# A change to a kernel

A Trainium2 kernel in Tile. Each change is traced through the code before it is run; then its result is given, and at the end why.

## The inputs

From the reference program:

~~~python
D_MODEL = 1024
BATCH = 1
SEQ = 512
DEPTH = 1
DEC_BATCH = 1
DEC_SEQ = 1024
PAST_LEN = 128
GRID_W = 64
NA_HEADS = 8
NA_HEAD_DIM = D_MODEL // 16
NA_WIDTH = NA_HEADS * NA_HEAD_DIM
NA_KH_MAX = 8
NA_KW = 16
GLA_HEADS = 4
GLA_KEY_WIDTH = D_MODEL // 4
GLA_VAL_WIDTH = D_MODEL // 2
GLA_DK = GLA_KEY_WIDTH // GLA_HEADS
GLA_DV = GLA_VAL_WIDTH // GLA_HEADS
GLA_GATE_RANK = 16
GLA_GATE_NORMALIZER = 16.0
GLA_CHUNK = 16
D_FF = 4 * D_MODEL
RMS_EPS = 1e-6
IN_WIDTHS = (NA_WIDTH, NA_WIDTH, NA_WIDTH, GLA_KEY_WIDTH, GLA_KEY_WIDTH, GLA_VAL_WIDTH, GLA_VAL_WIDTH, GLA_GATE_RANK, GLA_GATE_RANK, D_MODEL, D_MODEL)
D_IN = sum(IN_WIDTHS)
kernel_name = 'hybrid_na_gla_encoder'
_first_inputs = setup_inputs
_narrow_inputs = setup_inputs
~~~

The reference program's inputs, by name, type and shape:

~~~text
x_prompt: float32 [1, 512, 1024]
x_sample: float32 [1, 1024, 1024]
norm_mix_g: float32 [1, 1024]
w_in: float32 [1, 1024, 5152]
b_in: float32 [1, 5152]
na_rpb: float32 [1, 8, 15, 31]
gk_fwd_w: float32 [1, 16, 256]
gk_fwd_b: float32 [1, 256]
gk_bwd_w: float32 [1, 16, 256]
gk_bwd_b: float32 [1, 256]
gla_norm_g: float32 [1, 128]
w_br_na: float32 [1, 512, 1024]
w_br_gla: float32 [1, 512, 1024]
w_out: float32 [1, 1024, 1024]
norm_mlp_g: float32 [1, 1024]
w_up: float32 [1, 1024, 4096]
w_down: float32 [1, 4096, 1024]
norm_final_g: float32 [1024]
~~~

## The kernel

This version passes the check below. Parts that the changes do not touch are left out, as marked.

~~~python
from contextlib import ExitStack
import numpy as np
import concourse.bass as bass
import concourse.tile as tile
from concourse import mybir
from concourse._compat import with_exitstack
F32 = mybir.dt.float32
F32R = mybir.dt.float32r
U8 = mybir.dt.uint8
AF = mybir.ActivationFunctionType
ALU = mybir.AluOpType
PSUM = bass.MemoryType.PSUM
DRAM = bass.MemoryType.DRAM
NT = 1536
# ... lines 15 to 21 left out
class Ring:
    def __init__(self, nc, raw, rawtag, nraw, pool, tag, nslots, items):
        self.nc, self.raw, self.pool, self.items = nc, raw, pool, items
        self.rawtag, self.tag, self.nraw, self.nslots = rawtag, tag, nraw, nslots
        self.loaded, self.parts = [], []
    def load(self):
        i = len(self.loaded)
        t = self.raw.tile([128, 1024], F32, tag=self.rawtag, bufs=self.nraw, name=f"{self.tag}r{i}")
        self.nc.sync.dma_start(t, self.items[i])
        self.loaded.append(t)
    def split(self):
        i = len(self.parts)
        t = self.loaded[i]
        hi = self.pool.tile([128, 1024], F32R, tag=self.tag + "h", bufs=self.nslots, name=f"{self.tag}h{i}")
        lo = self.pool.tile([128, 1024], F32R, tag=self.tag + "l", bufs=self.nslots, name=f"{self.tag}l{i}")
        self.nc.scalar.activation(hi, t, AF.Copy)
        self.nc.vector.tensor_tensor(lo, t, hi.bitcast(F32), op=ALU.subtract)
        self.parts.append((hi, lo))
    def fill(self, live):
        n = len(self.items)
        while True:
            if len(self.loaded) < n and len(self.loaded) - len(self.parts) < self.nraw:
                self.load()
            elif len(self.parts) < len(self.loaded) and len(self.parts) - live < self.nslots:
                self.split()
            else:
                return
    def step(self, live):
        if len(self.parts) < min(len(self.items), live + self.nslots):
            if len(self.loaded) == len(self.parts):
                self.load()
            self.split()
            if len(self.loaded) < len(self.items):
                self.load()
    def get(self, i):
        return self.parts[i]
@with_exitstack
def tile_trunk(ctx: ExitStack, tc: tile.TileContext, d: dict, y: bass.AP):
    nc = tc.nc
    V, A, G, T, SP = nc.vector, nc.scalar, nc.gpsimd, nc.tensor, nc.sync
    dr = ctx.enter_context(tc.tile_pool(name="dr", bufs=1, space=DRAM))
# ... lines 63 to 73 left out
    h_d = dr.tile([NT, 1024], F32, name="h_d")
    t_d = dr.tile([32, 128, 1024], F32, name="t_d")
    def right(name, bufs=1):
        es = ExitStack()
        return es, es.enter_context(tc.tile_pool(name=name, bufs=bufs, side="right"))
    cst = ctx.enter_context(tc.tile_pool(name="cst", bufs=1))
    rnge = ExitStack()
    raw = rnge.enter_context(tc.tile_pool(name="raw", bufs=1))
    rngp = rnge.enter_context(tc.tile_pool(name="rng", bufs=1))
    banks = {}
    def psum_pool(name, **bufs):
        es = ExitStack()
        banks["pool"] = es.enter_context(tc.tile_pool(name=name, bufs=1, space=PSUM))
        banks["bufs"] = bufs
        return es
    uid = [0]
    def ps(tag):
        uid[0] += 1
        return banks["pool"].tile([128, 512], F32, tag=tag, bufs=banks["bufs"][tag], name=f"ps{tag}{uid[0]}")
    ST = {"q0": 0, "q1": 1, "k0": 2, "k1": 3}
    items, where = [], {}
    def add(name, *aps):
        where[name] = len(items)
        items.extend(aps)
    def add_mv(b):
        add(f"mv{b}", d["wmv"][2 * b], d["wmv"][2 * b + 1])
    for n in ("q0", "k0", "q1"):
        add(n, d["wst"][ST[n]])
    add_mv(4)
    add("k1", d["wst"][3])
    add_mv(1)
    add_mv(5)
    add_mv(2)
    add_mv(3)
    for i in range(8):
        add(f"na{i}", d["wst"][4 + i])
    for i in range(16):
        add(f"gate{i}", d["wst"][12 + i])
# ... lines 112 to 121 stand in the diff
        V.tensor_tensor(lo, src, hi.bitcast(F32), op=ALU.subtract)
    ident = cst.tile([128, 128], F32, name="ident")
    nhalf = cst.tile([128, 4], F32, name="nhalf")
    V.memset(nhalf, -0.5)
    one = cst.tile([128, 1], F32, name="one")
    V.memset(one, 1.0)
    epst = cst.tile([128, 1], F32, name="epst")
    V.memset(epst, EPS)
    def rstd_of(ss, n):
        w = ss.shape[1]
        A.activation(ss, ss, AF.Identity, scale=1.0 / n, bias=epst)
        G.tensor_tensor(ss, ss, nhalf[:, :w], op=ALU.pow)
    def norm_a(src, pool, tag, bufs):
        uid[0] += 1
        xn = pool.tile([128, 1024], F32, tag=tag, bufs=bufs, name=f"xn{uid[0]}")
        ss = pool.tile([128, 1], F32, tag="ss", bufs=4, name=f"ss{uid[0]}")
        A.activation(xn, src, AF.Square, accum_out=ss)
        rstd_of(ss, 1024)
        return xn, ss
    def norm_b(src, gb, xs):
        xn, ss = xs
        V.scalar_tensor_tensor(out=xn, in0=src, scalar=ss, in1=gb, op0=ALU.mult, op1=ALU.mult)
        return xn
    def transp_tile(xn, hi, lo, tag):
        for half in range(2):
            pt = ps(tag)
            for k in range(4):
                T.transpose(pt[:, k * 128:(k + 1) * 128], xn[:, (half * 4 + k) * 128:(half * 4 + k + 1) * 128], ident)
            p3 = pt.rearrange("p (k t) -> p k t", k=4)
            h = hi[:, half * 4:half * 4 + 4]
            A.activation(h, p3, AF.Copy)
            V.tensor_tensor(lo[:, half * 4:half * 4 + 4], p3, h.bitcast(F32), op=ALU.subtract)
# ... lines 154 to 163 left out
    def dense_cm(wname, seg, evac):
        s, si = SEGS[seg]
        wi = where[wname]
        def mm():
            if seg == 0:
                ring.fill(wi)
            hi, lo = ring.get(wi)
            p = ps("d")
            xh, xl = u_hi[s], u_lo[s]
            sl = slice(si * 512, si * 512 + 512)
            for k in range(8):
                wh, wl = hi[:, k * 128:(k + 1) * 128], lo[:, k * 128:(k + 1) * 128]
                T.matmul(p, wh, xh[:, k, sl], start=(k == 0), stop=False)
                T.matmul(p, wh, xl[:, k, sl], start=False, stop=False)
# ... lines 178 to 190 left out
    def tm_half(p, b, i, half):
        hi, lo = ring.get(where[f"mv{b}"] + half)
        for kk in range(4):
            k = half * 4 + kk
            xh, xl = tok_ap(u_hi, k, i), tok_ap(u_lo, k, i)
            wh, wl = hi[:, kk * 256:(kk + 1) * 256], lo[:, kk * 256:(kk + 1) * 256]
# ... lines 197 to 200 left out
    def dense_tm(b, i, evac):
        wi = where[f"mv{b}"]
# ... lines 203 to 221 left out
    def out_cm(dst, cb, row, scale=False):
# ... lines 223 to 231 left out
    def out_na(dst, cb, pair, isq):
        def evac(p, seg):
# ... lines 234 to 243 left out
            hi = stg2.tile([128, n, 8, w], F32R, tag="svr", bufs=1, name=f"nh{uid[0]}")
            lo = stg2.tile([128, n, 8, w], F32R, tag="svl", bufs=1, name=f"nl{uid[0]}")
# ... lines 246 to 279 left out
    def run_dense(units, side=None, period=5.2):
# ... lines 281 to 307 left out
        hi = p0.tile([128, 1152], F32R, tag="v0h", bufs=2, name=f"v0h{half}")
        lo = p0.tile([128, 1152], F32R, tag="v0l", bufs=2, name=f"v0l{half}")
# ... lines 310 to 357 left out
        xn = {}
# ... lines 359 to 411 left out
    for _ in ns:
# ... lines 413 to 457 left out
    for _ in gsd:
# ... lines 459 to 466 left out
        def load(i):
            pair, s, si = segs[i]
            n = SEQ_LEN[s] // 128
            w = f"{pair}{s}{si}"
            t0 = SEQ_OFF[s] + si * 512
            r = slice(pair * 128, pair * 128 + 128)
            q = gl.tile([128, 512], F32, tag="q", bufs=2, name=f"q{w}")
            k = gl.tile([128, 512], F32, tag="k", bufs=2, name=f"k{w}")
            Y = gl.tile([128, 1024], F32, tag="Y", bufs=2, name=f"Y{w}")
            SP.dma_start(q, glaq_d[r, t0:t0 + 512])
            SP.dma_start(k, glak_d[r, t0:t0 + 512])
            SP.dma_start(Y[:, :512], la_d[2 + pair][:, t0:t0 + 512])
            SP.dma_start(Y[:, 512:], la_d[pair][:, t0:t0 + 512])
            return q, k, Y
# ... lines 481 to 495 left out
        A.activation(two, ident, AF.Copy, scale=0.0, bias=2.0)
# ... lines 497 to 691 left out
    for n_, dst, cb in (("k1", glak_d, 3),):
# ... lines 693 to 704 left out
    for _ in gs:
        pass
    flush()
    for _ in gs:
# ... lines 709 to 714 left out
    ks, qh, ql, vs = {}, {}, {}, {}
    pt = {}
    for hf in range(2):
# ... lines 718 to 728 left out
        for dct, nm in ((ks, "ks"), (qh, "qh"), (ql, "ql")):
            dct[s] = na.tile([128, n], F32, tag=f"{nm}{s}", name=f"{nm}{s}{h}")
        SP.dma_start(ks[s], nk_d[s][h].rearrange("t d n -> (t d) n"))
        for part, dct in enumerate((qh, ql)):
# ... lines 733 to 755 left out
    def subs(s, it):
# ... lines 757 to 767 left out
        for j in PITEM[it]:
# ... lines 769 to 772 left out
            out.append(dict(q=j * 128, k=(g0, ng, 0, 64), win=tl[:, o:o + ng * 64].rearrange("p (g w) -> p g w", g=ng),
                            bias=btile[s, j].rearrange("p (g w) -> p g w", g=ng),
# ... lines 775 to 778 left out
    def st_a(s, h, it):
        x = Item()
        x.s, x.h, x.it, x.u = s, h, it, f"{s}{h}{it}"
        x.ks, x.qf = ks[s].bitcast(F32R).rearrange("p (g y) -> p g y", g=8), [qh[s].bitcast(F32R), ql[s].bitcast(F32R)]
        x.subs = subs(s, it)
        for b in x.subs:
            p = ps("a")
            g0, ng, o, w = b["k"]
            kk = x.ks[:, g0:g0 + ng, o:o + w]
# ... lines 788 to 802 left out
    def st_c(x):
# ... lines 804 to 809 left out
        hi = na.tile([128, 1024], F32R, tag="pth", bufs=2, name=f"pth{x.u}")
        lo = na.tile([128, 1024], F32R, tag="ptl", bufs=2, name=f"ptl{x.u}")
        for b0 in range(0, len(seq), 4):
            part = seq[b0:b0 + 4]
# ... lines 814 to 816 left out
            wd = len(part) * 128
            sl = slice(b0 * 128, b0 * 128 + wd)
            A.activation(hi[:, sl], p[:, :wd], AF.Copy)
            V.tensor_tensor(lo[:, sl], p[:, :wd], hi[:, sl].bitcast(F32), op=ALU.subtract)
        x.hi, x.lo, x.seq = hi, lo, seq
# ... lines 822 to 832 left out
        for i, (sl, g, o, wd) in enumerate(mv):
# ... lines 834 to 836 left out
    def st_e(x, p, oT):
# ... lines 838 to 840 left out
        if x.s == "S":
            o4 = oT.rearrange("p (r j c) -> p j r c", r=16, j=4, c=16)[:, x.it]
            V.tensor_tensor(o4, p[0:64, :256].rearrange("p (r c) -> p r c", r=16), t.rearrange("p (r c) -> p r c", r=16), op=ALU.add)
        else:
            o4 = oT[:, :512].rearrange("p (r j c) -> p j r c", r=8, j=4, c=16)[:, 0::3] if x.it == 0 else oT[:, :512].rearrange("p (r j c) -> p j r c", r=8, j=4, c=16)[:, 1:3]
            V.tensor_tensor(o4, p[0:64, :256].rearrange("p (j r c) -> p j r c", j=2, r=8), t.rearrange("p (j r c) -> p j r c", j=2, r=8), op=ALU.add)
    def na_all():
# ... lines 848 to 858 left out
        for i in range(len(work) + 3):
            if q3 is not None:
# ... lines 861 to 866 left out
            if q2 is not None:
# ... lines 868 to 874 left out
            if q1 is not None:
# ... lines 876 to 878 left out
            if cur is not None:
# ... lines 880 to 887 left out
                    na_load_v("P", h)
            yield 1
    nag = na_all()
    run_dense(gates[NG:45], nag, 3.47)
    for _ in nag:
        pass
    for _ in nag:
# ... lines 895 to 907 stand in the diff
        def load(e):
# ... lines 909 to 938 stand in the diff
        pass
    flush()
    for _ in pr:
        pass
    xre.close()
# ... lines 944 to 962 stand in the diff
        for b in range(2):
            t = p2.tile([128, GT], F32, tag=("ra", "rb")[b], bufs=3, name=f"sg{g}{i}{b}")
            SP.dma_start(t, gate_d[b * 1024 + i * 128:b * 1024 + (i + 1) * 128, g * GT:(g + 1) * GT])
            sgs[i].append(t)
# ... lines 967 to 974 stand in the diff
        a11, a21, a12, a22 = re[:, :384], re[:, 384:], ro[:, :384], ro[:, 384:]
        s1, s2, s3, s4 = s12[:, :384], s12[:, 384:], s34[:, :384], s34[:, 384:]
        V.tensor_tensor(s1, a21, a22, op=ALU.add)
        V.tensor_tensor(s2, s1, a11, op=ALU.subtract)
        V.tensor_tensor(s3, a11, a21, op=ALU.subtract)
# ... lines 980 to 1006 stand in the diff
        (i, _, _), kh = steps[s]
        j = kh * 8 + jj
# ... lines 1009 to 1066 stand in the diff
                    cs = slice(c * 512, c * 512 + 512) if last else slice(0, 1024)
                    V.scalar_tensor_tensor(out=x[:, cs], in0=h[:, cs], scalar=ss, in1=gf[0][:, cs], op0=ALU.mult, op1=ALU.mult)
# ... lines 1069 to 1076 stand in the diff
            if u < 6 or u in range(8, 20, 2):
                r, x = (0, u) if u < 6 else (1, u // 2 - 4)
                row = x // 3 * GT + r * 384 + x % 3 * 128
                ht = D2[0].tile([128, 1024], F32, name=f"hb{r}{x}")
# ... lines 1081 to 1087 stand in the diff
            s2, t2 = divmod(u + 2, 6)
            if 1 <= t2 < 5:
                for jj in (2 * t2 - 2, 2 * t2 - 1):
                    b_load(s2 + 1, jj)
            ah, al = Ahl.pop(u)
            p = acc[t]
            for jj in range(8):
                bh, bl = Bhl[s, jj]
                T.matmul(p, ah[:, jj], bh, start=(new and jj == 0), stop=False, skip_group_check=True)
                T.matmul(p, ah[:, jj], bl, start=False, stop=False, skip_group_check=True)
                T.matmul(p, al[:, jj], bh, start=False, stop=(kh == 1 and jj == 7), skip_group_check=True)
            a_prep(u + 2)
            if 1 <= t < 5:
                b_prep(s + 1, 2 * t - 2)
                b_prep(s + 1, 2 * t - 1)
            while fo:
                fo.pop()()
            if kh == 1:
                h = hb[rh][t][:, chh * 512:chh * 512 + 512]
                V.tensor_tensor(h, p, h, op=ALU.add)
# ... lines 1108 to 1117 stand in the diff
            while so:
                SP.dma_start(*so.pop(0))
        while fo:
# ... lines 1121 to 1275 stand in the diff
    d = {}
    c = np.ascontiguousarray
    d["x"] = np.concatenate([np.asarray(x_prompt)[0], np.asarray(x_sample)[0]], 0)
    w, b = np.asarray(w_in)[0], np.asarray(b_in)[0]
    naq, nak, nav, gq, gk, gv, gg, lr, gates = 0, 512, 1024, 1536, 1792, 2048, 2560, 3072, 3104
    ar = np.arange(128)
    cols = [gq + ar, gq + 128 + ar, gk + ar, gk + 128 + ar]
    for i in range(4):
# ... lines 1284 to 1286 left out
    def stat(m):
        return m.reshape(-1, 128, m.shape[1]).transpose(1, 0, 2).reshape(128, -1)
    d["wst"] = c(np.stack([stat(w[:, i]) for i in cols]))
    d["bcol"] = c(np.stack([b[i] for i in cols], 1))
    mv = [gv, gv + 256, nav, nav + 256, gg, gg + 256]
    d["wmv"] = c(np.stack([stat(w[h * 512:(h + 1) * 512, m:m + 256]) for m in mv for h in range(2)]))
    v0 = np.concatenate([w[:, gv:gv + 256], w[:, lr:lr + 32]], 1)
    d["wv0"] = c(np.stack([stat(v0[h * 512:(h + 1) * 512]) for h in range(2)]))
    d["lrb"] = c(np.broadcast_to(b[lr:lr + 32], (128, 32)))
    d["brow"] = c(np.stack([np.broadcast_to(b[m:m + 256], (128, 256)) for m in mv]))
# ... lines 1297 to 1303 stand in the diff
    gkm = np.zeros((32, 512), f)
    gkm[:16, :256] = np.asarray(gk_fwd_w)[0]
    gkm[16:, 256:] = np.asarray(gk_bwd_w)[0]
    d["gkw"] = c(np.tile(gkm, (4, 1)))
    gkb = np.concatenate([np.asarray(gk_fwd_b)[0], np.asarray(gk_bwd_b)[0]])
    d["gkb"] = c(gkb.reshape(4, 128).T)
    for n, a in (("gmix", np.asarray(norm_mix_g)[0]), ("gmlp", np.asarray(norm_mlp_g)[0]), ("gfin", np.asarray(norm_final_g))):
        d[n] = c(np.broadcast_to(a, (128, 1024)))
    d["gng"] = c(np.broadcast_to(np.asarray(gla_norm_g)[0], (128, 128)))
    d["ident"] = np.eye(128, dtype=f)
    m = np.zeros((128, 5, 128), f)
    jj, ii = np.meshgrid(ar, ar, indexing="ij")
    for l in range(5):
        m[:, l] = ((jj >> (l + 1)) == (ii >> (l + 1))) & ((jj >> l) != (ii >> l))
# ... lines 1318 to 1320 left out
def _na_bias(rpb):
    tabs = []
    def tab(rows, qr0, j, kr0, nkr):
# ... lines 1324 to 1334 left out
        return np.where(ok[None], rpb[:, dr, dc], np.float32(NEG))
    for j in range(4):
        tabs.append(tab(16, 0, j, 0, 11))
        tabs.append(tab(16, 8, j, 4, 12))
    for j in range(4):
        tabs.append(tab(8, 0, j, 0, 8))
    return np.ascontiguousarray(np.concatenate(tabs, 2).astype(np.float32))
def kernel(**inputs):
# ... lines 1343 to 1347 left out
    for name, a in data.items():
        a = np.ascontiguousarray(a)
        arrays[f"in_{name}_dram"] = a
        aps[name] = nc.dram_tensor(f"in_{name}_dram", a.shape, mybir.dt.from_np(a.dtype), kind="ExternalInput").ap()
# ... lines 1352 to 1358 left out
~~~

## The check

Each version is built for the chip and then run in the instruction-level simulator with its race detector on. The run must end, and the outputs must be finite and agree with the reference within bounds. A version can fail by a data race, a semaphore race, a deadlock, NaN or inf, wrong values, a read of memory that it has not written, or a refusal by the build. The simulator fills memory that was never written with NaN and refuses most reads of bytes that still belong to an earlier tile. Tile gives a tile its slot at its first write; tiles of one tag take their slots in the order in which the code first writes them, while other ready work may be reordered; a deadlock over slots is found when the kernel is built.

## Change 1, to the kernel above

~~~diff
--- before.py
+++ after.py
@@ -112,10 +112,7 @@
     for g in range(2):
         for i in range(8):
             add(f"br{g}.{i}", d["wbr"][i])
-        for i in range(3):
-            add(f"out{g}.{i}", d["wout"][2 * i], d["wout"][2 * i + 1])
-        for i in range(32):
-            add(f"up{g}.{i}", d["wup"][i])
+        add(f"out{g}", *[d["wout"][i] for i in range(8)])
     ring = Ring(nc, raw, "wraw", 2, rngp, "w", 3, items)
     def split_act(hi, lo, src):
         A.activation(hi, src, AF.Copy)
@@ -895,13 +892,16 @@
         pass
     nae.close()
     GT = 768
-    axe, ax = right("ax")
-    x_, h_ = {}, {}
-    def big(pool, tag, nm):
-        return [pool.tile([128, 8, GT], F32R, tag=tag, bufs=2, name=f"{nm}{c}") for c in "hl"]
-    def prep_side(g, pool, tag, xrp, xtag, nb, ahead):
+    Re, R = right("R")
+    x_, m_, h_, st_, c_ = {}, {}, {}, {}, {}
+    def b24(shape, dt, nm):
+        return R.tile([128] + shape, dt, tag="b24", bufs=2, name=nm)
+    def q12(shape, nm):
+        return p2.tile([128] + shape, F32R, tag="q12", bufs=8, name=nm)
+    def halves(nm):
+        return [[q12([4, GT], f"{nm}{c}{e}") for e in range(2)] for c in "hl"]
+    def prep_side(g, xrp, xtag, nb, wd):
         base = g * GT
-        x_[g] = big(pool, tag, f"x{g}")
         xh, xl = x_[g]
         todo = [("g", i) for i in range(6)] + [("n", i) for i in range(8)]
         ld = {}
@@ -909,30 +909,32 @@
             if e >= len(todo):
                 return
             kind, i = todo[e]
-            t = xrp.tile([128, 512 if g == 0 else 1024], F32, tag=xtag, bufs=nb, name=f"xr{g}{e}")[:, :512]
+            t = xrp.tile([128, wd], F32, tag=xtag, bufs=nb, name=f"xr{g}{e}")[:, :512]
             if kind == "n":
                 SP.dma_start(t[:, :384], nao_d[i // 2 * 128:(i // 2 + 1) * 128, base + i % 2 * 384:base + i % 2 * 384 + 384])
             else:
                 SP.dma_start(t, go_d[base + i * 128:base + (i + 1) * 128])
             ld[e] = t
-        for e in range(ahead):
+        for e in range(nb):
             load(e)
         yield 1
         for e, (kind, i) in enumerate(todo):
             t = ld.pop(e)
             if kind == "n":
                 sl = slice(i % 2 * 384, i % 2 * 384 + 384)
-                split_act(xh[:, i // 2, sl], xl[:, i // 2, sl], t[:, :384])
+                split_act(xh[0][:, i // 2, sl], xl[0][:, i // 2, sl], t[:, :384])
             else:
                 p = ps("b")
                 for k in range(4):
                     T.transpose(p[:, k * 128:(k + 1) * 128], t[:, k * 128:(k + 1) * 128], ident)
                 sl = slice(i * 128, (i + 1) * 128)
-                split_act(xh[:, 4:8, sl], xl[:, 4:8, sl], p.rearrange("p (k t) -> p k t", k=4))
-            load(e + ahead)
+                split_act(xh[1][:, :, sl], xl[1][:, :, sl], p.rearrange("p (k t) -> p k t", k=4))
+            load(e + nb)
             yield 1
+    x0 = [b24([8, GT], F32R, f"x0{c}") for c in "hl"]
+    x_[0] = [[t[:, 0:4], t[:, 4:8]] for t in x0]
     xre, xr = right("xr")
-    pr = prep_side(0, ax, "actA", xr, "xr", 6, 6)
+    pr = prep_side(0, xr, "xr", 4, 512)
     next(pr)
     run_dense(gates[45:], pr, 1.0)
     for _ in pr:
@@ -944,19 +946,8 @@
     ph1.close()
     p2e = ExitStack()
     p2 = p2e.enter_context(tc.tile_pool(name="p2", bufs=1))
-    wde, wd = right("wd")
-    dn = Ring(nc, wd, "draw", 1, wd, "dn", 2, [a for _ in range(2) for a in [d["wout"][6], d["wout"][7]]])
-    dn.load()
-    def load_h(g):
-        h_[g] = []
-        for t in range(6):
-            x = p2.tile([128, 1024], F32, tag=f"h{t}", name=f"h{g}{t}")
-            SP.dma_start(x, d["x"][g * GT + t * 128:g * GT + (t + 1) * 128])
-            h_[g].append(x)
-    def load_g(pool, nm, g):
-        t = pool.tile([128, 1024], F32, tag="gn", name=f"{nm}{g}")
-        SP.dma_start(t, d[nm])
-        return t
+    def tmp(nm):
+        return R.tile([128, 1024], F32, tag="tmp", bufs=2, name=nm)
     sgs = {}
     def sg_load(g, i):
         sgs[i] = []
@@ -967,8 +958,158 @@
     def sg_act(i):
         for t in sgs[i]:
             A.activation(t, t, AF.Sigmoid)
+    def br(g, hook):
+        m_[g] = halves(f"m{g}")
+        mh, ml = m_[g]
+        xh, xl = x_[g]
+        late = []
+        for i in range(8):
+            wi = where[f"br{g}.{i}"]
+            ring.fill(wi)
+            if i + 2 < 8:
+                sg_load(g, i + 2)
+            if i + 1 < 8:
+                sg_act(i + 1)
+            sg = sgs.pop(i)
+            wh, wl = ring.get(wi)
+            for hf in range(2):
+                sl = slice(hf * 384, hf * 384 + 384)
+                for b in (1, 0):
+                    p = ps(("da", "cb")[hf][b])
+                    for k in range(4):
+                        e = b * 4 + k
+                        es = slice(e * 128, e * 128 + 128)
+                        T.matmul(p[:, :384], wh[:, es], xh[b][:, k, sl], start=(k == 0), stop=False)
+                        T.matmul(p[:, :384], wh[:, es], xl[b][:, k, sl], start=False, stop=False)
+                        T.matmul(p[:, :384], wl[:, es], xh[b][:, k, sl], start=False, stop=(k == 3))
+                    if hf and not b and i == 6:
+                        ring.fill(wi + 1)
+                    V.tensor_tensor(sg[b][:, sl], p[:, :384], sg[b][:, sl], op=ALU.mult)
+                V.tensor_tensor(sg[0][:, sl], sg[0][:, sl], sg[1][:, sl], op=ALU.add)
+                mo = mh[i // 4][:, i % 4, sl]
+                A.activation(mo, sg[0][:, sl], AF.Copy)
+                if late:
+                    late.pop()()
+                late.append(lambda o=ml[i // 4][:, i % 4, sl], a=sg[0][:, sl], b=mo: V.tensor_tensor(o, a, b.bitcast(F32), op=ALU.subtract))
+                if i == 7:
+                    late.pop()()
+            hook(i)
+    ssa, ssb = {}, {}
+    def load_h(g):
+        h_[g] = b24([6, 1024], F32, f"h{g}")
+        for t in range(6):
+            SP.dma_start(h_[g][:, t], d["x"][g * GT + t * 128:g * GT + (t + 1) * 128])
+    def square(g, t, half):
+        s = p2.tile([128, 1], F32, name=f"ss{g}{t}{half}")
+        junk = p2.tile([128, GT], F32, tag="ra", bufs=3, name=f"jk{g}{t}{half}")
+        A.activation(junk[:, :512], h_[g][:, t, half * 512:half * 512 + 512], AF.Square, accum_out=s)
+        if half == 0:
+            A.activation(s, s, AF.Identity, scale=1.0 / 1024, bias=epst)
+            ssa[g, t] = s
+        else:
+            A.activation(s, s, AF.Identity, scale=1.0 / 1024, bias=ssa[g, t])
+            G.tensor_tensor(s, s, nhalf[:, :1], op=ALU.pow)
+            ssb[g, t] = s
+    def norm_h(g, t):
+        h = h_[g][:, t]
+        V.scalar_tensor_tensor(out=h, in0=h, scalar=ssb[g, t], in1=gm, op0=ALU.mult, op1=ALU.mult)
+    def trans_h(g, t):
+        for half in range(2):
+            pt = ps("d")
+            for k in range(4):
+                T.transpose(pt[:, k * 128:(k + 1) * 128], h_[g][:, t, (half * 4 + k) * 128:(half * 4 + k + 1) * 128], ident)
+            A.activation(st_[g][:, t // 3 * 2 + half, :, t % 3 * 128:t % 3 * 128 + 128], pt.rearrange("p (k t) -> p k t", k=4), AF.Copy)
+    def h_out(g, t):
+        SP.dma_start(h_d[g * GT + t * 128:g * GT + (t + 1) * 128], h_[g][:, t])
+    def wout(g, hook):
+        mh, ml = m_[g]
+        for n in range(2):
+            for kq in range(4):
+                wi = where[f"out{g}"] + n * 4 + kq
+                ring.fill(wi)
+                if kq == 0:
+                    acc = [ps("aabbcc"[t]) for t in range(6)]
+                wh, wl = ring.get(wi)
+                for t in range(6):
+                    sl = slice(t * 128, t * 128 + 128)
+                    for kk in range(2):
+                        k = kq * 2 + kk
+                        es = slice(kk * 512, kk * 512 + 512)
+                        a, b = mh[k // 4][:, k % 4, sl], ml[k // 4][:, k % 4, sl]
+                        T.matmul(acc[t], a, wh[:, es], start=(k == 0), stop=False, skip_group_check=True)
+                        T.matmul(acc[t], a, wl[:, es], start=False, stop=False, skip_group_check=True)
+                        T.matmul(acc[t], b, wh[:, es], start=False, stop=(k == 7), skip_group_check=True)
+                    if kq == 3:
+                        hs = h_[g][:, t, n * 512:n * 512 + 512]
+                        V.tensor_tensor(hs, acc[t], hs, op=ALU.add)
+                hook(n * 4 + kq)
     LEFT = ("11", "12", "22", "s1", "s2", "s3", "s4")
     Ad = {(i, kh, g): dr.tile([3, 128, 8, 128], F32, name=f"ad{i}{kh}{g}") for i in LEFT for kh in range(2) for g in range(2)}
+    def t_load(j, x=None):
+        if x is None:
+            x = [tmp(f"tq{j}{e}") for e in range(2)]
+        for e in range(2):
+            SP.dma_start(x[e], d["wdn"][2 * j + e])
+        return x
+    def t_sums(j, x):
+        b11, b12, b21, b22 = x[0][:, :512], x[0][:, 512:], x[1][:, :512], x[1][:, 512:]
+        V.tensor_tensor(b11, b12, b11, op=ALU.subtract)
+        V.tensor_tensor(b12, b22, b12, op=ALU.subtract)
+        V.tensor_tensor(b22, b22, b11, op=ALU.subtract)
+        V.tensor_tensor(b21, b21, b22, op=ALU.subtract)
+        for e in range(2):
+            SP.dma_start(t_d[2 * j + e], x[e])
+    tq = {}
+    BANK = (0, 1, 0, 2, 0, 1, 0)
+    def part(g, i, src, e):
+        if e == 0:
+            c_[g, i] = q12([2, 4, 384], f"c{g}{i}")
+        c, ks = c_[g, i], slice(2 * e, 2 * e + 2)
+        A.activation(c[:, 0, ks], src, AF.Copy)
+        V.tensor_tensor(c[:, 1, ks], src, c[:, 0, ks].bitcast(F32), op=ALU.subtract)
+    def factors(g, s1, s4):
+        q = [[st_[g][:, x, 2 * e:2 * e + 2] for e in range(2)] for x in range(4)]
+        sub = lambda o, a, b: V.tensor_tensor(o, a, b, op=ALU.subtract)
+        out = {}
+        for e in range(2):
+            out["p1", e] = lambda e=e: part(g, 0, q[0][e], e)
+            out["s1", e] = lambda e=e: V.tensor_tensor(s1[e], q[2][e], q[3][e], op=ALU.add)
+            out["p5", e] = lambda e=e: part(g, 1, s1[e], e)
+            out["s3", e] = lambda e=e: sub(q[2][e], q[0][e], q[2][e])
+            out["s2", e] = lambda e=e: sub(q[0][e], s1[e], q[0][e])
+            out["p6", e] = lambda e=e: part(g, 2, q[0][e], e)
+            out["p2", e] = lambda e=e: part(g, 3, q[1][e], e)
+            out["s4", e] = lambda e=e: sub(s4[e] if s4 else q[1][e], q[1][e], q[0][e])
+            out["p7", e] = lambda e=e: part(g, 4, q[2][e], e)
+            out["p3", e] = lambda e=e: part(g, 5, s4[e] if s4 else q[1][e], e)
+            out["p4", e] = lambda e=e: part(g, 6, q[3][e], e)
+        return out
+    uraw, uhl, utile = {}, {}, [None]
+    def u_load(p):
+        if p < 32:
+            x = [raw.tile([128, 1024], F32, tag="wraw", bufs=2, name=f"ux{p}{e}") if p % 2 == 0 else tmp(f"ux{p}{e}") for e in range(2)]
+            for e in range(2):
+                SP.dma_start(x[e], d["wup"][p % 16 * 2 + e])
+            uraw[p] = x
+    def u_prep(n):
+        if n >= 224:
+            return
+        p, i = divmod(n, 7)
+        x = uraw[p]
+        b11, b21, b12, b22 = x[0][:, :512], x[0][:, 512:], x[1][:, :512], x[1][:, 512:]
+        src = (b11, b11, b11, b21, b12, b22, b21)[i]
+        op = {1: (b11, b12, b11), 2: (b11, b22, b11), 4: (b12, b22, b12), 6: (b21, b21, b11)}.get(i)
+        if op:
+            V.tensor_tensor(*op, op=ALU.subtract)
+        if n % 2 == 0:
+            utile[0] = [rngp.tile([128, 1024], F32R, tag=f"w{c}", bufs=3, name=f"uw{c}{n}") for c in "hl"]
+        sl = slice(n % 2 * 512, n % 2 * 512 + 512)
+        hi, lo = utile[0][0][:, sl], utile[0][1][:, sl]
+        split_act(hi, lo, src)
+        uhl[n] = hi, lo
+        if i == 6:
+            uraw.pop(p)
+            u_load(p + 2)
     def left_factors(g, j, re, ro):
         s12 = p2.tile([128, GT], F32, tag="ra", bufs=3, name=f"s12{g}{j}")
         s34 = p2.tile([128, GT], F32, tag="rb", bufs=3, name=f"s34{g}{j}")
@@ -980,27 +1121,86 @@
         V.tensor_tensor(s4, a12, s2, op=ALU.subtract)
         for i, x in zip(LEFT, (a11, a12, a22, s1, s2, s3, s4)):
             SP.dma_start(Ad[i, j // 8, g][:, :, j % 8].rearrange("t p c -> p t c"), x.rearrange("p (t c) -> p t c", t=3))
+    def up_all(side):
+        tail = [None]
+        for n in range(224):
+            p, i = divmod(n, 7)
+            g, j = divmod(p, 16)
+            if i == 0:
+                bank = {}
+                sc = p2.tile([128, GT], F32, tag="ra", bufs=3, name=f"sc{p}")
+                sd = p2.tile([128, GT], F32, tag="rb", bufs=3, name=f"sd{p}")
+            b = BANK[i]
+            new = b not in bank
+            if new:
+                bank[b] = ps("abc"[b])[:, :384]
+            wh, wl = uhl.pop(n)
+            c = c_[g, i]
+            for k in range(4):
+                es = slice(k * 128, k * 128 + 128)
+                T.matmul(bank[b], wh[:, es], c[:, 0, k], start=(new and k == 0), stop=False, skip_group_check=True)
+                T.matmul(bank[b], wh[:, es], c[:, 1, k], start=False, stop=False, skip_group_check=True)
+                T.matmul(bank[b], wl[:, es], c[:, 0, k], start=False, stop=(k == 3), skip_group_check=True)
+            if i == 0 and tail[0]:
+                tail[0]()
+            elif i == 1:
+                A.activation(sc[:, :384], bank[0], AF.Copy)
+            elif i == 2:
+                A.activation(sc[:, 384:], bank[1], AF.Copy)
+            elif i == 3:
+                A.activation(sd[:, :384], bank[0], AF.Copy)
+            elif i == 4:
+                re = p2.tile([128, GT], F32, tag="ra", bufs=3, name=f"re{p}")
+                ro = p2.tile([128, GT], F32, tag="rb", bufs=3, name=f"ro{p}")
+                V.tensor_tensor(re[:, :384], bank[2], sc[:, :384], op=ALU.add)
+                A.activation(re[:, :384], re[:, :384], AF.Relu)
+                A.activation(re[:, :384], re[:, :384], AF.Square)
+            elif i == 5:
+                V.tensor_tensor(ro[:, 384:], bank[0], sc[:, 384:], op=ALU.add)
+            elif i == 6:
+                V.tensor_tensor(ro[:, :384], bank[1], sd[:, :384], op=ALU.add)
+                A.activation(ro, ro, AF.Relu)
+                A.activation(ro, ro, AF.Square)
+                def end(g=g, j=j, re=re, ro=ro, x=bank[0]):
+                    A.activation(re[:, 384:], x, AF.Relu)
+                    A.activation(re[:, 384:], re[:, 384:], AF.Square)
+                    left_factors(g, j, re, ro)
+                tail[0] = end
+            u_prep(n + 4)
+            for f in side.get(n, ()):
+                f()
+        tail[0]()
     PROD = [("11", 0, (0, 0)), ("s2", 0, (0, 1)), ("s3", 0, (1, 1)), ("22", 0, (1, 0)), ("s1", 1, (1, 1)), ("s4", 1, (0, 1)), ("12", 2, (0, 0))]
     RIGHT = {"11": "11", "s2": "t2", "s3": "t3", "22": "t4", "s1": "t1", "s4": "22", "12": "21"}
     steps = [(x, kh) for x in PROD for kh in range(2)]
     units = [(s, t) for s in range(14) for t in range(6)]
-    D1, D2 = [None], [None]
-    Araw, Ahl, Bhl = {}, {}, {}
+    D2, D3, dt = [None], [None], {}
+    Araw, Ahl, Bhl, Braw = {}, {}, {}, {}
+    def dt_tile(e):
+        dt[e] = b24([6144], F32R, f"dt{e}")
     def a_load(u):
         if u < len(units):
             s, t = units[u]
             (i, _, _), kh = steps[s]
-            x = D1[0].tile([128, 8, 128], F32R, tag="al", bufs=4, name=f"al{u}")
+            if u < 2:
+                x = dt[1][:, 2048 + u * 2048:3072 + u * 2048].rearrange("p (k c) -> p k c", k=8)
+            else:
+                x = D2[0].tile([128, 8, 128], F32R, tag="al", bufs=4, name=f"al{u}")
             SP.dma_start(x.bitcast(F32), Ad[i, kh, t // 3][t % 3])
             Araw[u] = x
     def a_prep(u):
         if u < len(units):
             lo = Araw.pop(u)
-            hi = D1[0].tile([128, 8, 128], F32R, tag="ah", bufs=4, name=f"ah{u}")
+            if u < 2:
+                hi = dt[1][:, 3072 + u * 2048:4096 + u * 2048].rearrange("p (k c) -> p k c", k=8)
+            else:
+                hi = D2[0].tile([128, 8, 128], F32R, tag="ah", bufs=4, name=f"ah{u}")
             A.activation(hi, lo.bitcast(F32), AF.Copy)
             V.tensor_tensor(lo, lo.bitcast(F32), hi.bitcast(F32), op=ALU.subtract)
             Ahl[u] = hi, lo
-    Braw = {}
+    def b0(jj, c):
+        o = jj % 6 * 1024 + c * 512
+        return dt[jj // 6][:, o:o + 512]
     def b_load(s, jj):
         if s >= 14:
             return
@@ -1009,58 +1209,40 @@
         w = RIGHT[i]
         src = d["wdn"] if w[0] != "t" else t_d
         e, c = {"11": (0, 0), "21": (1, 0), "22": (1, 1), "t1": (0, 0), "t3": (0, 1), "t4": (1, 0), "t2": (1, 1)}[w]
-        pool = D1[0] if s == 0 else D2[0]
-        x = pool.tile([128, 512], F32, tag="bq", bufs=2 if s == 0 else 12, name=f"bq{s}{jj}")
+        if s == 0:
+            x = b0(jj, 1).bitcast(F32)
+        else:
+            x = D2[0].tile([128, 512], F32, tag="bq", bufs=12, name=f"bq{s}{jj}")
         SP.dma_start(x, src[2 * j + e][:, c * 512:c * 512 + 512])
         Braw[s, jj] = x
     def b_prep(s, jj):
         if s >= 14:
             return
-        pool = (D1, D2)[s % 2][0]
-        hi = pool.tile([128, 512], F32R, tag="bh", bufs=8, name=f"bh{s}{jj}")
-        lo = pool.tile([128, 512], F32R, tag="bl", bufs=8, name=f"bl{s}{jj}")
-        split_act(hi, lo, Braw.pop((s, jj)))
+        x = Braw.pop((s, jj))
+        if s == 0:
+            hi, lo = b0(jj, 0), b0(jj, 1)
+        else:
+            pool = (D3, D2)[s % 2][0]
+            hi = pool.tile([128, 512], F32R, tag="bh", bufs=8, name=f"bh{s}{jj}")
+            lo = pool.tile([128, 512], F32R, tag="bl", bufs=8, name=f"bl{s}{jj}")
+        split_act(hi, lo, x)
         Bhl[s, jj] = hi, lo
-    def t_load(j, pool, tags):
-        x = [pool.tile([128, 1024], F32, tag=tags[e], bufs=2 if tags[0] == "dnh" else 4, name=f"tq{j}{e}") for e in range(2)]
-        for e in range(2):
-            SP.dma_start(x[e], d["wdn"][2 * j + e])
-        return x
-    def t_sums(j, x):
-        b11, b12, b21, b22 = x[0][:, :512], x[0][:, 512:], x[1][:, :512], x[1][:, 512:]
-        V.tensor_tensor(b11, b12, b11, op=ALU.subtract)
-        V.tensor_tensor(b12, b22, b12, op=ALU.subtract)
-        V.tensor_tensor(b22, b22, b11, op=ALU.subtract)
-        V.tensor_tensor(b21, b21, b22, op=ALU.subtract)
-        for e in range(2):
-            SP.dma_start(t_d[2 * j + e], x[e])
-    def d_start(part):
-        if part == 0:
-            for u in range(4):
-                a_load(u)
-        if part < 4:
-            b_load(0, 2 * part)
-            b_load(0, 2 * part + 1)
-        if part > 0:
-            b_prep(0, 2 * part - 2)
-            b_prep(0, 2 * part - 1)
-        if part in (2, 3):
-            a_prep(part - 2)
     def d_all():
-        hb, acc, ssa = ([], []), {}, {}
+        hb, acc, sa = ([], []), {}, {}
         gf = []
+        D3e = None
         def fin(t, rh, last=False):
             h = hb[rh][t]
             row = t // 3 * GT + rh * 384 + t % 3 * 128
-            x = D2[0].tile([128, 1024], F32, tag="x", bufs=3, name=f"xf{t}{rh}")
+            x = D3[0].tile([128, 1024], F32, tag="x", bufs=3, name=f"xf{t}{rh}")
             if rh:
-                ss = D2[0].tile([128, 1], F32, tag="ss", bufs=4, name=f"sf{t}")
+                ss = D3[0].tile([128, 1], F32, tag="ss", bufs=4, name=f"sf{t}")
                 A.activation(x, h, AF.Square, accum_out=ss)
                 rstd_of(ss, 1024)
             else:
-                ss = D2[0].tile([128, 1], F32, tag="ss", bufs=4, name=f"sg{t}")
+                ss = D3[0].tile([128, 1], F32, tag="ss", bufs=4, name=f"sg{t}")
                 A.activation(x[:, :512], h[:, :512], AF.Square, accum_out=ss)
-                A.activation(ss, ss, AF.Identity, scale=1.0 / 1024, bias=ssa[t])
+                A.activation(ss, ss, AF.Identity, scale=1.0 / 1024, bias=sa[t])
                 G.tensor_tensor(ss, ss, nhalf[:, :1], op=ALU.pow)
             def out():
                 for c in range(2 if last else 1):
@@ -1069,8 +1251,13 @@
                     so.append((y[row:row + 128, cs], x[:, cs]))
             return out
         fo, so = [], []
+        a_load(2)
+        a_load(3)
         for u, (s, t) in enumerate(units):
             (i, ch, (rh, chh)), kh = steps[s]
+            if u == 6:
+                Re.close()
+                D3e, D3[0] = right("D3")
             if t == 0 and kh == 0 and (s == 0 or steps[s - 1][0][1] != ch):
                 acc = {x: ps("aabbcc"[x]) for x in range(6)}
             new = kh == 0 and (s == 0 or steps[s - 1][0][1] != ch)
@@ -1081,7 +1268,8 @@
                 SP.dma_start(ht, h_d[row:row + 128])
                 hb[r].append(ht)
             if u == 40:
-                gf.append(load_g(D2[0], "gfin", 9))
+                gf.append(D3[0].tile([128, 1024], F32, name="gfin"))
+                SP.dma_start(gf[0], d["gfin"])
             if u == 0:
                 for jj in range(2):
                     b_load(1, jj)
@@ -1108,10 +1296,10 @@
                 if i == "s1":
                     fo.append(fin(t, 1))
                 elif i == "s4":
-                    ssa[t] = D2[0].tile([128, 1], F32, name=f"sa{t}")
-                    jk = D2[0].tile([128, 1024], F32, tag="x", bufs=3, name=f"jk{t}")
-                    A.activation(jk[:, :512], h, AF.Square, accum_out=ssa[t])
-                    A.activation(ssa[t], ssa[t], AF.Identity, scale=1.0 / 1024, bias=epst)
+                    sa[t] = D2[0].tile([128, 1], F32, name=f"sa{t}")
+                    jk = D3[0].tile([128, 1024], F32, tag="x", bufs=3, name=f"jk{t}")
+                    A.activation(jk[:, :512], h, AF.Square, accum_out=sa[t])
+                    A.activation(sa[t], sa[t], AF.Identity, scale=1.0 / 1024, bias=epst)
                 elif i == "12":
                     fo.append(fin(t, 0, t == 5))
             a_load(u + 4)
@@ -1121,155 +1309,121 @@
             fo.pop()()
         while so:
             SP.dma_start(*so.pop(0))
-    for g in range(2):
-        base = g * GT
-        d0 = g * 2
-        pa, pb = ((ax, "actA"), (p2, "actB")) if g == 0 else ((p2, "actB"), (ax, "actA"))
-        xh, xl = x_[g]
-        mh, ml = big(*pb, f"m{g}")
-        if g == 0:
-            sg_load(0, 0)
-        sg_load(g, 1)
-        sg_act(0)
-        load_h(g)
-        gm = load_g(p2, "gmlp", g)
-        late = []
-        for i in range(8):
-            wi = where[f"br{g}.{i}"]
-            ring.fill(wi)
-            if i + 2 < 8:
-                sg_load(g, i + 2)
-            if i + 1 < 8:
-                sg_act(i + 1)
-            sg = sgs.pop(i)
-            wh, wl = ring.get(wi)
-            for hf in range(2):
-                sl = slice(hf * 384, hf * 384 + 384)
-                for b in (1, 0):
-                    p = ps(("da", "cb")[hf][b])
-                    for k in range(4):
-                        e = b * 4 + k
-                        es = slice(e * 128, e * 128 + 128)
-                        T.matmul(p[:, :384], wh[:, es], xh[:, e, sl], start=(k == 0), stop=False)
-                        T.matmul(p[:, :384], wh[:, es], xl[:, e, sl], start=False, stop=False)
-                        T.matmul(p[:, :384], wl[:, es], xh[:, e, sl], start=False, stop=(k == 3))
-                    if hf and not b and i == 6:
-                        ring.fill(wi + 1)
-                    V.tensor_tensor(sg[b][:, sl], p[:, :384], sg[b][:, sl], op=ALU.mult)
-                V.tensor_tensor(sg[0][:, sl], sg[0][:, sl], sg[1][:, sl], op=ALU.add)
-                A.activation(mh[:, i, sl], sg[0][:, sl], AF.Copy)
-                if late:
-                    late.pop()()
-                late.append(lambda o=ml[:, i, sl], a=sg[0][:, sl], b=mh[:, i, sl]: V.tensor_tensor(o, a, b.bitcast(F32), op=ALU.subtract))
-                if i == 7:
-                    late.pop()()
-        x2h, x2l = big(*pa, f"n{g}")
-        def x2(t, xn):
-            sl = slice(t * 128, t * 128 + 128)
-            transp_tile(xn, x2h[:, :, sl], x2l[:, :, sl], "b")
-        xns = {}
-        def wout_mm(tt, b):
-            if b < 3:
-                r, wi = ring, where[f"out{g}.{b}"]
-            else:
-                r, wi = dn, d0
-            p = [ps("d") for _ in tt]
-            for half in range(2):
-                if half and len(tt) > 1:
-                    ring.fill(wi + 1)
-                wh, wl = r.get(wi + half)
-                for e, t in enumerate(tt):
-                    sl = slice(t * 128, t * 128 + 128)
-                    for kk in range(4):
-                        k = half * 4 + kk
-                        es = slice(kk * 256, kk * 256 + 256)
-                        T.matmul(p[e][:, :256], mh[:, k, sl], wh[:, es], start=(k == 0), stop=False)
-                        T.matmul(p[e][:, :256], mh[:, k, sl], wl[:, es], start=False, stop=False)
-                        T.matmul(p[e][:, :256], ml[:, k, sl], wh[:, es], start=False, stop=(k == 7))
-                    if half:
-                        hs = h_[g][t][:, b * 256:(b + 1) * 256]
-                        V.tensor_tensor(hs, p[e][:, :256], hs, op=ALU.add)
-        for b in range(2):
-            for t in range(4):
-                wout_mm((t,), b)
-                if t == 0:
-                    ring.fill(where[f"out{g}.{b}"])
-                if t == 2:
-                    dn.step(d0)
-            wout_mm((4, 5), b)
-        ring.fill(where[f"out{g}.2"])
-        for t in range(6):
-            wout_mm((t,), 2)
-            if t > 0:
-                norm_b(h_[g][t - 1], gm, xns[t - 1])
-            if t > 1:
-                x2(t - 2, xns.pop(t - 2)[0])
-            wout_mm((t,), 3)
-            xns[t] = norm_a(h_[g][t], p2, "tmp", 3)
-        ring.step(where[f"up{g}.0"])
-        ring.step(where[f"up{g}.0"])
-        hd = {}
-        def up(f, hf):
-            wi = where[f"up{g}.{f}"]
-            wh, wl = ring.get(wi)
-            if hf == 0:
-                hd[f] = p2.tile([128, GT], F32, tag=("ra", "rb")[f % 2], bufs=3, name=f"r{g}{f}")
-            sl = slice(hf * 384, hf * 384 + 384)
-            p = ps("d")
-            for k in range(8):
-                es = slice(k * 128, k * 128 + 128)
-                T.matmul(p[:, :384], wh[:, es], x2h[:, k, sl], start=(k == 0), stop=False)
-                T.matmul(p[:, :384], wh[:, es], x2l[:, k, sl], start=False, stop=False)
-                T.matmul(p[:, :384], wl[:, es], x2h[:, k, sl], start=False, stop=(k == 7))
-            r = hd[f][:, sl]
-            A.activation(r, p[:, :384], AF.Relu)
-            V.tensor_tensor(r, r, r, op=ALU.mult)
-        def h_out(t):
-            SP.dma_start(h_d[base + t * 128:base + (t + 1) * 128], h_[g][t])
-        if g == 1:
-            wde.close()
-            axe.close()
-        for t in range(4):
-            h_out(t)
-        up(0, 0)
-        norm_b(h_[g][5], gm, xns[5])
-        x2(4, xns.pop(4)[0])
-        up(1, 0)
-        x2(5, xns.pop(5)[0])
-        for t in range(4, 6):
-            h_out(t)
-        pr = prep_side(1, p2, "actB", p2, "tmp", 3, 2) if g == 0 else None
-        for f in range(32):
-            if f > 1:
-                up(f, 0)
-            up(f, 1)
-            ring.fill(where[f"up{g}.{f}"] + 1)
-            if f % 2:
-                left_factors(g, f // 2, hd.pop(f - 1), hd.pop(f))
-            if pr is not None and f not in (1, 2):
-                next(pr, 0)
-            if g == 1 and f == 1:
-                D1e, D1[0] = right("D1")
-            if f % 3 == 2 and f < 28:
-                j = g * 8 + f // 3
-                if f > 2:
-                    t_sums(j - 1, tq)
-                if f < 26:
-                    tq = t_load(j, *((wd, ("dnh", "dnl")) if g == 0 else (D1[0], ("al", "ah"))))
-            if g == 1 and f >= 27:
-                d_start(f - 27)
-            if g == 0 and f == 31:
-                sg_load(1, 0)
-        if pr is not None:
-            for _ in pr:
-                pass
+        return D3e
+    x_[1] = halves("x1")
+    gm = R.tile([128, 1024], F32, name="gm")
+    SP.dma_start(gm, d["gmlp"])
+    pr = prep_side(1, R, "tmp", 2, 1024)
+    def hook_b0(i):
+        for _ in range(2):
+            next(pr, 0)
+    def hook_w0(b):
+        if b == 0:
+            load_h(0)
+        if b % 2 == 0:
+            tq[b // 2] = t_load(b // 2)
+        else:
+            t_sums(b // 2, tq.pop(b // 2))
+        if b >= 4:
+            for t in ((0, 1), (2, 3), (4, 5), ())[b - 4]:
+                square(0, t, 0)
+        if b >= 6:
+            sg_load(1, b - 6)
+    def hook_b1(i):
+        if i == 0:
+            for t in range(6):
+                h_out(0, t)
+            st_[0] = b24([4, 4, 384], F32, "st0")
+        if i < 6:
+            square(0, i, 1)
+        if 0 < i < 7:
+            norm_h(0, i - 1)
+        if i > 1:
+            trans_h(0, i - 2)
+        if i % 4 == 1:
+            tq[4 + i // 4] = t_load(4 + i // 4)
+        if i % 4 == 3:
+            t_sums(4 + i // 4, tq.pop(4 + i // 4))
+    fac = {}
+    def run(*names):
+        for g, nm in names:
+            for e in range(2):
+                fac[g][nm, e]()
+    def hook_w1(b):
+        if b == 0:
+            load_h(1)
+            s1 = [p2.tile([128, GT], F32, tag=t, bufs=3, name=f"s1{t}").rearrange("p (k c) -> p k c", k=2) for t in ("ra", "rb")]
+            fac[0] = factors(0, s1, None)
+        if b % 2 == 0 and b < 6:
+            tq[6 + b // 2] = t_load(6 + b // 2)
+        elif b < 6:
+            t_sums(6 + b // 2, tq.pop(6 + b // 2))
+        if b >= 4:
+            for t in ((0, 1), (2, 3), (4, 5), ())[b - 4]:
+                square(1, t, 0)
+        run(*[(0, nm) for nm in (("p1",), ("s1",), ("p5",), ("s3", "s2"), ("p6",), ("p2",), ("s4",), ())[b]])
+        if b == 4:
+            u_load(0)
+        if b >= 5:
+            u_prep(2 * b - 10)
+            u_prep(2 * b - 9) if b < 7 else None
+        if b == 6:
+            u_load(1)
+    side = {}
+    def at(p, i, f):
+        side.setdefault(7 * p + i, []).append(f)
+    for x, nm in enumerate(("p7", "p3", "p4")):
+        for e in range(2):
+            at(0, 2 * x + e - (x > 1), lambda nm=nm, e=e: fac[0][nm, e]())
+    for t in range(6):
+        at(0, t, lambda t=t: h_out(1, t))
+        at(1 + t // 3, 2 * (t % 3), lambda t=t: square(1, t, 1))
+        at(2 + t, 4, lambda t=t: norm_h(1, t))
+        at(3 + t, 1, lambda t=t: trans_h(1, t))
+    def new_st1():
+        st_[1] = b24([4, 4, 384], F32, "st1")
+    at(2, 0, new_st1)
+    def new_tw():
+        tw = b24([6144], F32, "tw")
+        tq["tw"] = [tw[:, :1024], tw[:, 1024:2048]]
+        s1, s4 = [[tw[:, o + 768 * e:o + 768 * e + 768].rearrange("p (k c) -> p k c", k=2) for e in range(2)] for o in (2048, 3584)]
+        fac[1] = factors(1, s1, s4)
+    at(9, 0, new_tw)
+    for x, nm in enumerate(("p1", "s1", "s3", "s2", "s4")):
+        for e in range(2):
+            at(9 + x, 2 + 3 * e, lambda nm=nm, e=e: fac[1][nm, e]())
+    for x, nm in enumerate(("p5", "p6", "p2", "p7", "p3", "p4")):
+        for e in range(2):
+            at(15, 1 + 2 * x + e, lambda nm=nm, e=e: fac[1][nm, e]())
+    for j, p in zip(range(9, 16), (10, 12, 14, 19, 21, 23, 25)):
+        at(p, 3, lambda j=j: t_load(j, tq["tw"]))
+        at(p + 1, 3, lambda j=j: t_sums(j, tq["tw"]))
+    at(17, 6, lambda: dt_tile(0))
+    at(28, 0, lambda: dt_tile(1))
+    for jj in range(8):
+        at(23 + jj, 5, lambda jj=jj: b_load(0, jj))
+        at(24 + jj, 5, lambda jj=jj: b_prep(0, jj))
+    for u in range(2):
+        at(30, u, lambda u=u: a_load(u))
+        at(31, 3 + u, lambda u=u: a_prep(u))
+    sg_load(0, 0)
+    sg_load(0, 1)
+    sg_act(0)
+    br(0, hook_b0)
+    for _ in pr:
+        pass
+    wout(0, hook_w0)
+    sg_act(0)
+    br(1, hook_b1)
+    wout(1, hook_w1)
+    up_all(side)
     p2e.close()
     rnge.close()
     D2e = ExitStack()
     D2[0] = D2e.enter_context(tc.tile_pool(name="D2", bufs=1))
-    d_all()
+    D3e = d_all()
     D2e.close()
-    D1e.close()
+    D3e.close()
 def _layout(x_prompt, x_sample, norm_mix_g, w_in, b_in, na_rpb, gk_fwd_w, gk_fwd_b, gk_bwd_w, gk_bwd_b,
             gla_norm_g, w_br_na, w_br_gla, w_out, norm_mlp_g, w_up, w_down, norm_final_g):
     f = np.float32
@@ -1297,7 +1451,7 @@
     br = np.concatenate([np.asarray(w_br_na)[0], np.asarray(w_br_gla)[0]], 0)
     d["wbr"] = c(np.stack([stat(br[:, i * 128:(i + 1) * 128]) for i in range(8)]))
     wo = np.asarray(w_out)[0]
-    d["wout"] = c(np.stack([stat(wo[h * 512:(h + 1) * 512, m * 256:(m + 1) * 256]) for m in range(4) for h in range(2)]))
+    d["wout"] = c(np.stack([stat(wo[k * 256:(k + 1) * 256, n * 512:(n + 1) * 512]) for n in range(2) for k in range(4)]))
     wu = np.asarray(w_up)[0]
     d["wup"] = c(np.stack([stat(wu[:, i * 128:(i + 1) * 128]) for i in range(32)]))
     d["wdn"] = c(np.asarray(w_down)[0].reshape(32, 128, 1024))
~~~

### Trace

**1. Inventory by hunk.**
- Ring items: `out{g}` becomes eight `wout` tiles; `up` items leave the ring.
- Right pool `R`: `b24` (2 slots), `tmp` (2), `gm`. `q12` (8 slots) sits in `p2`. `prep_side` writes halves.
- The `dn` ring and `load_g` go. New `br`, `square`, `norm_h`, `trans_h`, `wout`.
- New `factors`, `u_load`, `u_prep`, `up_all`: seven products per pair of up blocks, on PSUM tags a, b, c.
- Down stage: step 0 operands live in `dt`; `D3` replaces `D1`.
- The driver is now hooks and the `side` table. `_layout` re-cuts `wout`.

**2. `wout` layout.** Tile `n*4+k` is rows `k*256..` and columns `n*512..`, and `stat` gives two k blocks of 512. The kernel reads `kk*512` with `k = kq*2 + kk`. For n=1, kq=3, kk=1 it takes k=7 and index 7, whose columns are 512..1023, and adds into `n * 512`. The shapes agree. Six accumulators use `"aabbcc"`, the allocation `d_all` also makes, and each sum opens its own bank.

**3. `b24` rotation.** First writes run x0h, x0l, h0, st0, h1, st1, tw, dt0, dt1. Is each predecessor finished?
- h0 is written after `br(0)`.
- st0 is written at hook i=2 and takes the other x0 slot.
- h1 comes after `trans_h(0, 5)` at i=7.
- st1 is first written at (3,1); st0 is last read by `p4` at n=4.
- tw is written from p=10; h1 is last read at (8,1).
- dt0 is written at (23,5); st1 ends at n=117.
- dt1 is written at (29,5); tw ends at (26,3), where `t_sums(15)` runs.

No cycle appears.

**4. `q12` rotation.** x1 and m0 fill eight. m1 takes m0's four after `wout(0)`. c0_0 to c0_3 take x1's four in `wout(1)`, and c0_4 to c0_6 follow m1. c1_0 is the eighth. c1_1 at n=106 needs c0_0, last read at n=105. The last, c1_6, is written at n=116 and 117 and read at n=118. Every write precedes its read.

**5. Product algebra.** `st_` index `t//3*2+half` gives A11, A12, A21, A22. Weights are `b11, b21, b12, b22`. The intended right factors are B11; T1=B12-B11; T2=B22-T1; B21; T3=B22-B12; B22; B21-T2. The left ones are A11, S1, S2, A12, S3, S4, A22. With `BANK = (0, 1, 0, 2, 0, 1, 0)`:
- bank 0 holds P1, then +P6, +P7, and the last product;
- `re[:, :384]` = P2+P1;
- `ro[:, 384:]` = P1+P6+P7+P5;
- `ro[:, :384]` = (P5+P3)+(P1+P6);
- `re[:, 384:]` is bank 0 at the end.

These are the four correct quadrants, if each right factor is what its index claims. In-place updates make that depend on each `u_prep` running exactly once.

**6. How often does each `u_prep` run?** In `hook_w1`: `u_prep(2 * b - 10)` and `u_prep(2 * b - 9) if b < 7 else None`.
- b=5: n=0 and 1.
- b=6: n=2 and 3.
- b=7: n=4.

Then `up_all` at n=0 runs `u_prep(n + 4)`, which is n=4 again. Nothing guards it: `if n >= 224` does not apply, and `uraw.pop(p)` happens only at i=6, so `uraw[0]` is still there.

For n=4, i=4, `op` is `(b12, b22, b12)`. The first call leaves b12 = B22-B12. The second computes B22-(B22-B12) = B12. Then `split_act(hi, lo, src)` writes B12 to a fresh pair, and `uhl[n] = hi, lo` replaces the good one. At n=4 the matmul computes S3·B12 instead of S3·(B22-B12).

A middle trip, n=100, calls only `u_prep(104)`; the last, n=223, returns at once. Only p=0 is damaged.

**7. Does the repeat hang or race first?** `n % 2 == 0` takes a fourth `wh`/`wl` pair with `bufs=3`: uw0, uw2, the discarded uw4, the new uw4. The discarded pair is read by no matmul, and its two writes and the split's own read of `hi` come earlier, so its release waits on nothing later. The new pair can start. The second subtraction writes b12 after the first split reads it, and Tile orders that. The name `uwh4` is used twice; nothing printed shows that names must be unique.

**8. Size of the error.** For p=0, bank 0 is wrong from i=4. C21 and C22 are wrong: 256 of 4096 hidden units, for tokens 384..767 of group 0. The error is S3·(2·B12-B22), as large as the terms themselves. After Relu and Square it goes through `left_factors` into `Ad`, then through the down projection into `y`. No later line restores it. It stays finite.

**9. Raw slots at the handover.** `u_load(0)` at b=4 asks for two `wraw` slots while ring item n-1 is loaded but not split. Its split comes in `ring.fill` at b=5 and needs only a `w` slot, freed by the b=4 matmuls, and a load already issued. It does not need `ux0`, so there is no cycle.

**10. Space in the up phase.** `ra`/`rb` 18432, `q12` 98304, 24 `ss` tiles at 32 = 768, raw 8192, rng 24576, R 49152+8192+4096 = 61440. The sum is 211712. The visible `cst` tiles are 512+3·32 = 608, giving 212320 against about 208 KiB. Other `cst` tiles may be in lines left out, so a refusal cannot be excluded and is not shown.

**11. Down stage.** D2 needs 49152+24576+32768+32768+192 = 139456, beside R's 61440: it fits. D3 opens at u=6, after step 0 has read `dt`. `dt[1]` holds jj 6 and 7 in 0..2047 and the two A pairs in 2048..6143, disjoint. `b_prep` for s=2 first runs at u=7, with D3 open.

**12. Weighing.** The repeated `u_prep(4)` is certain on every schedule and gives finite, wrong hidden values. The tight space total and the duplicate name are only possible build refusals. The forecast is wrong values.

Verdict before the run: it gives wrong values (chance of passing: 4 in 100).

### Result

The version deadlocked.

~~~text
DeadlockException: Deadlock detected!
Tile jk001_10602 (needed by I-10603, InstActivation from kernel.py::1005) is waiting for a slot of tag 'ra' of pool 'p2' (bufs=3); all of that tag's slots are held by sg100_10453, sg110_10511, sg120_10527.
Tile wr59_10610 (needed by I-10611, InstDMACopy from kernel.py::30) is waiting for a slot of tag 'wraw' of pool 'raw' (bufs=2); all of that tag's slots are held by wr57_10461, wr58_10525.
If the tiles on a line above must be live at the same time, raise bufs= for their tag or give some of them another tag.
  line 1507, in kernel: with tile.TileContext(nc) as tc:
~~~

## Trying a fix

jk001 is the junk tile of `square(0, 0, 1)`, called by `hook_b1(0)`. The three `ra` slots hold sg100, sg110 and sg120, because `br(1)` has loaded ahead to i=2. The last reader of sg100 is the subtraction that `late` holds back until i=1, after `hook(i)`. The added `hook(i)` with that junk tile set this off. The Square blocks the scalar queue before the split of wr57; wr59 waits for that split, and the held-back subtraction stands behind the split's own subtraction on the vector queue. A repair can place sg100's last read before the hook; flushing `late` at the end of each i does so without a fourth slot. Step 6's repeated `u_prep(4)` is a separate certain fault, cured too: b=7 must leave n=4 to `up_all`.

~~~diff
--- before.py
+++ after.py
@@ -992,5 +992,5 @@
                     late.pop()()
                 late.append(lambda o=ml[i // 4][:, i % 4, sl], a=sg[0][:, sl], b=mo: V.tensor_tensor(o, a, b.bitcast(F32), op=ALU.subtract))
-                if i == 7:
+                if hf:
                     late.pop()()
             hook(i)
@@ -1365,7 +1365,7 @@
         if b == 4:
             u_load(0)
-        if b >= 5:
+        if b in (5, 6):
             u_prep(2 * b - 10)
-            u_prep(2 * b - 9) if b < 7 else None
+            u_prep(2 * b - 9)
         if b == 6:
             u_load(1)
~~~

At each hook only the next two gate pairs stay live, so junk gets the third `ra` slot, and the following gate load needs only the finished Square. No space is added. The early flush only waits for a copy already issued. With n=4 prepared once, the seven products match their quadrants and three `w` pairs suffice. The remaining risks are SBUF space, tight by step 10, and a fault in the down stage that the deadlock hid; a pass is more likely than not. Chance of passing: 77 in 100.

The patched version was refused by the build.

~~~text
DOES NOT COMPILE: [INTERNAL_ERROR] [NCC_INLA001] Unhandled exception with message: === BIR verification failed ===
Reason: Instruction output is consumed by FP32r matmult I-16601 but is not rounded to FP32r
Instruction: I-15360
Opcode: DMACopy
Instruction Source: (DMACopy: I-15360)Source Kernel "kernel:"File "kernel.py",line 1216
Output index: 0
Argument AP:
Access Pattern: [[6144,128],[1,512]]
Offset: 512
Memory Location: {dt0_14488}@SB<0,167904>(128x24576)#Internal DebugInfo: <dt0_14488||[128, 6144]>
[cut]
~~~

### A second try, on top of the first

The first cure let the build schedule the kernel; the deadlock is gone, and a fault that it hid shows. The message, which is cut, says that matmul I-16601 consumes output of DMA I-15360, which is not rounded to FP32r. The DMA writes dt0, row 6144, offset 512, count 512: `b0(0, 1)`, where `b_load(0, 0)` lands raw weights and `b_prep` later writes `lo` in place. The in-place subtraction later rewrites that part of `dt0`; `al` tiles, loaded from `Ad`, are treated the same way in the passing kernel. `a_load` for u below 2 also lands raw data in `dt[1]`. A repair can land raw data in a tile no matmul reads; the eighth `q12` slot is free then.

~~~diff
--- before.py
+++ after.py
@@ -1178,4 +1178,6 @@
     Araw, Ahl, Bhl, Braw = {}, {}, {}, {}
     def dt_tile(e):
+        if e == 0:
+            dt["x"] = p2.tile([128, 3072], F32, tag="q12", bufs=8, name="dx")
         dt[e] = b24([6144], F32R, f"dt{e}")
     def a_load(u):
@@ -1184,18 +1186,20 @@
             (i, _, _), kh = steps[s]
             if u < 2:
-                x = dt[1][:, 2048 + u * 2048:3072 + u * 2048].rearrange("p (k c) -> p k c", k=8)
+                x = dt["x"][:, u * 1024:u * 1024 + 1024].rearrange("p (k c) -> p k c", k=8)
             else:
                 x = D2[0].tile([128, 8, 128], F32R, tag="al", bufs=4, name=f"al{u}")
-            SP.dma_start(x.bitcast(F32), Ad[i, kh, t // 3][t % 3])
+            SP.dma_start(x if u < 2 else x.bitcast(F32), Ad[i, kh, t // 3][t % 3])
             Araw[u] = x
     def a_prep(u):
         if u < len(units):
             lo = Araw.pop(u)
+            src = lo if u < 2 else lo.bitcast(F32)
             if u < 2:
+                lo = dt[1][:, 2048 + u * 2048:3072 + u * 2048].rearrange("p (k c) -> p k c", k=8)
                 hi = dt[1][:, 3072 + u * 2048:4096 + u * 2048].rearrange("p (k c) -> p k c", k=8)
             else:
                 hi = D2[0].tile([128, 8, 128], F32R, tag="ah", bufs=4, name=f"ah{u}")
-            A.activation(hi, lo.bitcast(F32), AF.Copy)
-            V.tensor_tensor(lo, lo.bitcast(F32), hi.bitcast(F32), op=ALU.subtract)
+            A.activation(hi, src, AF.Copy)
+            V.tensor_tensor(lo, src, hi.bitcast(F32), op=ALU.subtract)
             Ahl[u] = hi, lo
     def b0(jj, c):
@@ -1211,5 +1215,5 @@
         e, c = {"11": (0, 0), "21": (1, 0), "22": (1, 1), "t1": (0, 0), "t3": (0, 1), "t4": (1, 0), "t2": (1, 1)}[w]
         if s == 0:
-            x = b0(jj, 1).bitcast(F32)
+            x = dt["x"][:, 2048 + jj % 2 * 512:2560 + jj % 2 * 512]
         else:
             x = D2[0].tile([128, 512], F32, tag="bq", bufs=12, name=f"bq{s}{jj}")
~~~

Every write into `dt` now comes from an activation or a subtraction with F32R output, and the raw tile is read by no matmul. It needs 3072 words: two A tiles of 1024 and two B halves of 512, exactly one `q12` slot. From p=23 the seven `c1` tiles leave that eighth slot free, and nothing else asks for one. The `b24` first writes only move later. What remains is a value or ordering fault in stages no run has reached. Chance of passing: 85 in 100.

The patched version passed the check.

The run confirms that the patched version builds and passes; it was not run on a chip. The deadlock is cured, and the separate raw tile cures the FP32r refusal for the check. The flush gives up the carry of the second-half subtraction into the next trip, in `br(0)` too, where `hook_b0` takes no `ra` tile. Junk in tag `rb`, whose sigmoid tile of trip i has its last read before the hook, might mend it as well; that was not run. The `u_prep`, `a_load` and `a_prep` hunks were not tested alone.

## Why change 1 failed

The deciding rule is that a tag's slot is freed only after its last accessor. The check text says when a slot is given; the deadlock message's "held by" shows the slots still kept. Before the change the same `late` was harmless, since the branch loop had no hook and no junk tile in `ra`.

The second rule comes from the build's refusal, here of `b_load`'s DMA from a kernel input: as the message puts it, output that an FP32r matmul consumes must be rounded to FP32r. Every such value was in fact rewritten before its matmul, by `split_act` in `b_prep` and by the activation and subtraction in `a_prep`, yet the build still counted the raw DMA as a source. So the last patch mends no wrong value: the matmuls read the same rounded values as before it. Before the change `b_load` used a separate F32 `bq` tile for step 0.

On a chip. The build stops while the instructions are being ordered, so no program exists and nothing reaches a chip.

The trace in hindsight. No step counted tag `ra` inside `br(1)`. Step 1 lists `square` without its `tag="ra", bufs=3`; steps 3, 4, 7 and 9 examine `b24`, `q12`, `w` and `wraw`, and step 10 gives `ra` only a size. The squares in `hook_w0` are safe: they run at b=4 to 6, before the sigmoid tiles of group 1 fill the tag.

Step 11 checked that the parts of `dt[1]` are disjoint, but not that DMAs land raw data in tiles that FP32r matmuls read. Step 12 ranked wrong values first, though a build deadlock comes before any value, and the possible refusals it named were not the one that came. The repeat found in step 6 is real in the printed code, but its wrong values were never run; the patched version prepares 0 to 3 before `up_all`, which prepares 4 once.

To carry over. When a hook adds a scratch tile to an existing rotating tag, count the live tiles of that tag at the call, including those whose last read sits in a deferred closure issued after the hook. When separate tiles are merged into one, check again who writes raw data into it and which matmuls read it.
